# A change to a kernel

A Trainium2 kernel in raw Bass. Each change is traced through the code before it is run; then its result is given, and at the end why.

## The inputs

From the reference program:

~~~python
D_MODEL = 1024
BATCH = 1
SEQ = 256
DEPTH = 2
N_A_LAYERS = DEPTH // 2
N_B_LAYERS = DEPTH - N_A_LAYERS
LRU_WIDTH = 1280
LRU_BLOCK = 256
LRU_HEADS = LRU_WIDTH // LRU_BLOCK
CONV_WIDTH = 4
LRU_C = 8.0
N_HEADS = 8
N_KV_HEADS = 4
HEAD_DIM = 128
KV_GROUP = N_HEADS // N_KV_HEADS
MOBA_BLOCK = 256
MOBA_TOPK = 3
Q_CHUNK = 16
REL_BUCKETS = 32
REL_MAX_DIST = 128
D_FF = -(-8 * D_MODEL // (3 * 256)) * 256
RMS_EPS = 1e-6
NEG_INF = -1e30
DEPTH_2 = 1
GRID_W = 64
NORM_EPS = 1e-6
RWKV_HEADS = 8
RWKV_HEAD = 64
RWKV_W = RWKV_HEADS * RWKV_HEAD
DECAY_LORA = 64
ICLR_LORA = 64
GATE_LORA = 128
VRES_LORA = 32
RWKV_LN_EPS = 64e-5
N_DIR = 2
RWKV_COLS = 3 * RWKV_W + N_DIR * DECAY_LORA + N_DIR * ICLR_LORA + GATE_LORA
POOL_WINDOWS = (2, 4, 8, 16)
POOL_GROUPS = len(POOL_WINDOWS)
POOL_GROUP_W = 128
POOL_W = POOL_GROUPS * POOL_GROUP_W
ATT_HEADS = 8
ATT_KV_HEADS = 2
ATT_GROUP = ATT_HEADS // ATT_KV_HEADS
ATT_HEAD = 64
ATT_W = ATT_HEADS * ATT_HEAD
ROPE_THETA = 10000.0
def setup_inputs(seed=0):
    out = dict(first_inputs(seed))
    for name, value in second_inputs(seed + 1).items():
        if name != "x":
            out[name + "_2"] = value
    return out
def setup_inputs(seed=0):
    import zlib
    import numpy as np
    out = dict(_drawn_inputs(seed))
    spreads = {}
    factors = {'norm_mix': 5.992,
     'norm_ffn': 4.035,
     'lru_b_gates': 8.0,
     'kv_mod_b': 5.261,
     'kv_norm': 8.0,
     'rel_bias': 3.622,
     'rwkv_w2_2': 4.364,
     'rwkv_k_k_2': 3.687,
     'rwkv_ln_w_2': 3.194,
     'rwkv_ln_b_2': 7.976,
     'q_norm_2': 8.0,
     'k_norm_2': 8.0,
     'norm_ffn_2': 2.979}
    for name, (base, spread) in spreads.items():
        noise = np.random.default_rng([zlib.crc32(name.encode()), seed]).standard_normal(out[name].shape)
        drawn = base * np.exp(spread * noise) if base else spread * noise
        out[name] = __import__('jax').numpy.asarray(drawn.astype(out[name].dtype))
    for name, factor in factors.items():
        out[name] = (out[name] * factor).astype(out[name].dtype)
    return out
~~~

## The kernel

This version passes the check below. Parts that the changes do not touch are left out, as marked.

~~~python
import contextlib
import itertools
import math
import numpy as np
import concourse.bass as bass
from concourse import mybir
F32 = mybir.dt.float32
ALU = mybir.AluOpType
ACT = mybir.ActivationFunctionType
AX = mybir.AxisListType.X
P = 128
T = 256
NT = T // P
D = 1024
KD = D // P
LRU = 1280
KL = LRU // P
LRU_HEADS = 5
FF = 2816
KF = FF // P
HEADS, KV_HEADS, HD = 8, 4, 128
BUCKETS, MAX_DIST = 32, 128
NEG = -1e30
RW = 512
KR = RW // P
RWKV_COLS, POOL_W, ATT_COLS, GATE_COLS = 1920, 512, 768, 3072
WINDOWS = (2, 4, 8, 16)
EXPERTS, EFF, CAP = 16, 1024, 32
EPS = 1e-6
LN_EPS = 64e-5
# ... lines 31 to 63 stand in the diff
    return blocks * KD * (n + 1) // n_all - blocks * KD * n // n_all
NTILES = sum(n for _, n in SEGMENTS)
NCHUNKS = NTILES // TPC
assert NTILES % TPC == 0
class Counter:
    def __init__(self, sem):
        self.sem, self.count = sem, 0
# ... lines 71 to 73 left out
class Token:
    def __init__(self, counter, value, loop):
        self.counter, self.value, self.loop = counter, value, loop
# ... lines 77 to 79 left out
class Engine:
    def __init__(self, prog, name, counter):
        self.prog, self.name, self.c = prog, name, counter
        self.ops, self.seen = [], {}
    def wait(self, *toks):
        for t in toks:
            if t is None:
                continue
            if isinstance(t, (list, tuple)):
                self.wait(*t)
                continue
            if isinstance(t, Later):
                self.ops.append(("wait", t, self.prog.loop))
                continue
            key = (id(t.counter), id(t.loop))
            if self.seen.get(key, -1) < t.value:
                self.seen[key] = t.value
                self.ops.append(("wait", t, self.prog.loop))
    def do(self, fn, *toks, counter=None):
        self.wait(*toks)
# ... lines 100 to 103 left out
    def run(self, fn, *toks):
        self.wait(*toks)
        self.ops.append(("op", fn, None))
    def last(self):
        return Token(self.c, self.c.count, self.prog.loop) if self.c.count else None
    def emit(self, e, ops=None, i=None):
        for op in self.ops if ops is None else ops:
            if op[0] == "wait":
                _, t, here = op
                late = isinstance(t, Later)
# ... lines 114 to 121 left out
                e.wait_ge(t.counter.sem, v)
            elif op[0] == "op16":
                op[1](e, i).then_inc(op[2].sem, 16)
            elif op[0] == "op":
                ins = op[1](e, i)
                if op[2] is not None:
                    ins.then_inc(op[2].sem, 1)
# ... lines 129 to 131 left out
class Program:
# ... lines 133 to 137 left out
        self.engines = [self.pe, self.dve, self.act, self.pool]
    def counter(self, name):
        c = Counter(self.ctx.enter_context(self.nc.semaphore(name)))
        self.counters.append(c)
        return c
    def all_join(self):
        last = [e.last() for e in self.engines]
        for e in self.engines:
            e.wait(*last)
# ... lines 147 to 159 left out
        self.feed.tiles = first_tile + n * taken
# ... lines 161 to 163 left out
        for e, (ops, seen) in zip(self.engines, outer):
# ... lines 165 to 170 left out
        self.banks, self.reader, self.at, self.held = banks, [None] * len(banks), 0, set()
    def take(self, hold=False):
        while self.at in self.held:
            self.at = (self.at + 1) % len(self.banks)
        b = self.at
        self.at = (b + 1) % len(self.banks)
        if hold:
            self.held.add(b)
        return b, self.banks[b], self.reader[b]
    def release(self, b, reader):
        self.held.discard(b)
        self.reader[b] = reader
class Feed:
# ... lines 184 to 187 left out
        self.tiles = 0
    def tile(self, n=1):
        k = self.tiles % TPC
        assert k + n <= TPC
        s = self.tiles // TPC % SLOTS
        if k == 0:
            c = self.filled[s]
            c.count += 16
            self.prog.pe.wait(Token(c, c.count, self.prog.loop))
        self.tiles += n
        return self.ring[:, (s * TPC + k) * P:(s * TPC + k + n) * P]
    def ends_chunk(self):
        return self.tiles % TPC == 0
class Arena:
    def __init__(self, t, n):
        self.t, self.n, self.at, self.high = t, n, 0, 0
    def take(self, n):
        a = self.t[:, self.at:self.at + n]
        self.at += n
        self.high = max(self.high, self.at)
        assert self.at <= self.n, (self.at, self.n)
        return a
def tiles(ap, n):
    return ap.rearrange("p (a b) -> p a b", b=n)
def build(nc, weights, packed, x_in, bias_scratch, out):
    with contextlib.ExitStack() as ctx:
        pr = Program(nc, ctx)
        PE, V, A, G = pr.pe, pr.dve, pr.act, pr.pool
        def sbuf(name, n):
            return ctx.enter_context(nc.sbuf_tensor(name, [P, n], F32))
        ring = sbuf("weight_ring", SLOTS * TPC * P)
        pk = sbuf("packed_consts", NCOLS)
        xT_ = sbuf("residual_T", KD * T)
        hT_ = sbuf("normed_T", KD * T)
        mod = sbuf("modulation", 112)
        gain = sbuf("norm_gain", KD)
        silu_c = sbuf("silu_c", KD)
        silu32 = sbuf("silu_c_copies", 32 * KD)
        mod_rows = sbuf("modulation_rows", 512)
        rstd = sbuf("rstd", T)
        table_probe = sbuf("table_probe", 1)
        NAR = (nc.sbuf_bytes_remaining // 4 - 64) if not callable(nc.sbuf_bytes_remaining) else nc.sbuf_bytes_remaining() // 4 - 64
# ... lines 230 to 238 stand in the diff
            a = COLS[name][0] + j
            return pk[:, a:a + n]
        ident, ones, blk = col("ident", 0, P), col("ones", 0, P), col("blk", 0, P)
        for e in pr.engines:
            e.wait(packed_in)
        def mm(out, lhsT, rhs, start, stop, *toks, signal=False, weight=False):
            fn = lambda e, i: e.matmul(out(i) if callable(out) else out, lhsT, rhs(i) if callable(rhs) else rhs,
                                       start=start, stop=stop, skip_group_check=True)
            if weight and feed.ends_chunk():
                return PE.do(fn, *toks, counter=feed.freed)
            if signal:
                return PE.do(fn, *toks)
            PE.run(fn, *toks)
        def flip(out, in_, *toks, signal=True):
            n = in_.shape[0]
            fn = lambda e, i: e.transpose(out, in_, ident[0:n, 0:n])
            if signal:
                return PE.do(fn, *toks)
            PE.run(fn, *toks)
        def r(x, i):
            return x(i) if callable(x) else x
        def tt(eng, out, a, b, op, *toks):
            return eng.do(lambda e, i: e.tensor_tensor(r(out, i), r(a, i), r(b, i), op), *toks)
        def ts(eng, out, a, s1, s2, op0, op1, *toks):
            return eng.do(lambda e, i: e.tensor_scalar(r(out, i), r(a, i), r(s1, i), r(s2, i), op0, op1)
                          if s2 is not None else e.tensor_scalar(r(out, i), r(a, i), r(s1, i), None, op0), *toks)
        def stt(out, a, s, b, op0, op1, *toks):
            return V.do(lambda e, i: e.scalar_tensor_tensor(out=r(out, i), in0=r(a, i), scalar=r(s, i), in1=r(b, i),
                                                           op0=op0, op1=op1), *toks)
        def act(out, in_, f, *toks, **kw):
            return A.do(lambda e, i: e.activation(r(out, i), r(in_, i), f, **{k: r(v, i) for k, v in kw.items()}), *toks)
        def copy(eng, out, in_, *toks):
            if eng is A:
                return act(out, in_, ACT.Copy, *toks)
            if callable(out) or callable(in_):
                return eng.do(lambda e, i: e.tensor_scalar(r(out, i), r(in_, i), 1.0, None, ALU.mult), *toks)
            return eng.do(lambda e, i: e.tensor_copy(out, in_), *toks)
        def recip(out, in_, *toks):
            return V.do(lambda e, i: e.reciprocal(r(out, i), r(in_, i)), *toks)
        def sigmoid(out, in_, *toks, half_bias=None):
            kw = {"scale": 0.5}
            if half_bias is not None:
# ... lines 281 to 283 left out
        def linear(n_tiles, kt, rhs, ready, read):
            for n in range(n_tiles):
                b, bank, before = banks.take()
                for k in range(kt):
                    w = feed.tile()
                    t = mm(bank[:, 0:T], w, rhs(k), k == 0, k == kt - 1, before if k == 0 else None, ready(k),
                           signal=k == kt - 1, weight=True)
                banks.reader[b] = read(n, bank[:, 0:T], t)
            return t
        def linear_steps(n_tiles, kt, rhs, ready, read, b):
            for n in range(n_tiles):
                for k in range(kt):
                    t = mm(banks.banks[b][:, 0:T], feed.tile(), rhs(k), k == 0, k == kt - 1, banks.reader[b] if k == 0 else None,
                           ready(k), signal=k == kt - 1, weight=True)
                    if k == kt - 1:
                        banks.reader[b] = read(n, banks.banks[b][:, 0:T], t)
                    yield
        def squares(*toks):
# ... lines 302 to 309 stand in the diff
            table_used[0] = act(table_probe[:, :], col("one"), ACT.Sqrt, table_used[0])
        table_used = [None]
        def inv_sqrt(buf, src, scale, eps_col, *toks):
            t = act(buf, src, ACT.Sqrt, *toks, scale=scale, bias=col(eps_col))
# ... lines 314 to 326 stand in the diff
            return done
        def linear_residual(kt, rhs, ready, gate):
            sb_, sbank, s_before = banks.take(hold=True)
            pending = []
            def add_square():
                n, q = pending.pop(0)
                return mm(sbank[:, 0:T], ones, hT[:, n, :], n == 0, n == KD - 1, s_before, q, signal=True)
            def read(n, ps, t):
                g = gate if isinstance(gate, float) else gate[:, n:n + 1]
                t = t_new = stt(xT[:, n, :], ps, g, xT[:, n, :], ALU.mult, ALU.add, t)
                pending.append((n, act(hT[:, n, :], xT[:, n, :], ACT.Square, t)))
# ... lines 338 to 344 left out
        def swiglu(h, ready, gate, fill=None):
            arena.at = 0
            hid = tiles(arena.take(KF * T), T)
            sig = [arena.take(T) for _ in range(2)]
            done, free = [], [None, None]
            for f in range(KF):
                bg, gbank, g_before = banks.take()
                bu, ubank, u_before = banks.take()
                for bank, before in ((gbank, g_before), (ubank, u_before)):
                    for k in range(KD):
                        w = feed.tile()
                        t = mm(bank[:, 0:T], w, h[:, k, :], k == 0, k == KD - 1, before, ready[k],
                               signal=k == KD - 1, weight=True)
                    if bank is gbank:
                        tg = t
                s = sig[f % 2]
                t1 = act(s, gbank[:, 0:T], ACT.Tanh, tg, free[f % 2], scale=0.5)
                t1 = stt(s, s, 1.0, gbank[:, 0:T], ALU.add, ALU.mult, t1)
                banks.reader[bg] = t1
                t1 = stt(hid[:, f, :], s, 0.5, ubank[:, 0:T], ALU.mult, ALU.mult, t1, t)
                banks.reader[bu] = free[f % 2] = t1
                done.append(t1)
                if fill:
                    fill(f)
            return linear_residual(KF, lambda k: hid[:, k, :], lambda k: done[k], gate)
        def staggered(n, *stages):
            for i in range(n + max(o for o, _ in stages)):
                for o, f in stages:
# ... lines 373 to 401 stand in the diff
                    t1 = flip(bank[:, c * P:(c + 1) * P], mod_rows[:, c * P:(c + 1) * P], t, before)
                cols = bank[:, :].rearrange("p (c j r) -> p j c r", c=4, j=4)[:, :, :, 0]
# ... lines 404 to 409 stand in the diff
                next(gen)
        steps(mod_blocks(0), KD)
        def mods(layer, j):
            return mod[:, layer * 48 + j * KD:layer * 48 + (j + 1) * KD]
        arena.at = 0
        y_br = arena.take(KL * T)
        XW = T + 3
        xpad = tiles(arena.take(KL * XW), XW)
        xc = arena.take(KL * T)
        rg = arena.take(KL * T)
        ig = arena.take(KL * T)
        aa = arena.take(KL * T)
        gs = [arena.take(T) for _ in range(2)]
        cvec = arena.take(4 * KL)
        t_pad = G.do(lambda e, i: e.memset(xpad[:, :, 0:3], 0.0))
        t = act(cvec[:, 0:KL], col("lambda", 0, KL), ACT.Exp, scale=-1.0)
        t = act(cvec[:, 0:KL], cvec[:, 0:KL], ACT.Ln, t, bias=col("one"))
# ... lines 427 to 433 stand in the diff
            steps(early, mod_steps(n, 2 * KL, 2))
            if n < KL:
                t1 = copy(A, xpad[:, n, 3:XW], ps, t)
                o = xc[:, n * T:(n + 1) * T]
                t2 = ts(V, o, xpad[:, n, 0:T], col("conv_w", n), col("conv_b", n), ALU.mult, ALU.add, t1, t_pad)
                for k in range(1, 4):
                    t2 = stt(o, xpad[:, n, k:k + T], col("conv_w", k * KL + n), o, ALU.mult, ALU.add, t2)
                conv_done.append(t2)
                return t1
            n -= KL
            y, g = y_br[:, n * T:(n + 1) * T], gs[n % 2]
            t1 = copy(A, y, ps, t)
            t2 = tt(G, g, y, y, ALU.mult, t1, gs_free[n % 2])
            t2 = ts(G, g, g, 0.044715, 1.0, ALU.mult, ALU.add, t2)
            t2 = tt(G, g, g, y, ALU.mult, t2)
            t2 = act(g, g, ACT.Tanh, t2, scale=math.sqrt(2.0 / math.pi))
            gs_free[n % 2] = stt(y, g, 1.0, y, ALU.add, ALU.mult, t2)
# ... lines 451 to 457 stand in the diff
            def gate_read(n, ps, t):
                c = 2 * hh + n % 2
                o = slice(c * T, (c + 1) * T)
                if n < 2:
                    t1 = ts(V, rg[:, o], ps, col("b_gates", c), -80.0, ALU.add, ALU.max, t)
                    t_pre["r"] = act(rg[:, o], rg[:, o], ACT.Exp, t1, scale=-1.0)
                    return t1
                t1 = t_pre["i"] = act(ig[:, o], ps, ACT.Tanh, t, t_cv, scale=0.5, bias=cvec[:, 2 * KL + c:2 * KL + c + 1])
                return t1
            steps(later, MH)
# ... lines 468 to 470 left out
            t_ix = stt(ig[:, s], ig[:, s], 1.0, xc[:, s], ALU.add, ALU.mult, t_pre["i"], PE.last())
            for c in (2 * hh, 2 * hh + 1):
                o = slice(c * T, (c + 1) * T)
                act(aa[:, o], rg[:, o], ACT.Exp, t_r, scale=cvec[:, c:c + 1])
                t = act(rg[:, o], rg[:, o], ACT.Tanh, A.last(), scale=cvec[:, KL + c:KL + c + 1])
            t1 = tt(G, xc[:, s], aa[:, s], aa[:, s], ALU.mult, t, t_ix)
            t_w = stt(rg[:, s], xc[:, s], 1.0, rg[:, s], ALU.add, ALU.mult, t1)
        t_a = A.last()
        t_sq = act(rg, rg, ACT.Sqrt, t_w, scale=0.25)
        z_done = []
        for n in range(KL):
# ... lines 482 to 484 left out
            z_done.append(stt(ig[:, s], xc[:, s], 0.5, y_br[:, s], ALU.mult, ALU.mult, t, gelu_done[n]))
        steps(later, 2 * KD - LRU_HEADS * MH)
        sums = linear_residual(KL, lambda k: ig[:, k * T:(k + 1) * T], lambda k: z_done[k], mods(0, 2))
        pr.all_join()
        def ffn(layer, sums, fill=None):
            h = modulated(hT, f"norm_ffn{layer}", mods(layer, 3), mods(layer, 4), sums)
# ... lines 491 to 497 stand in the diff
        QT = tiles(arena.take(HEADS * T), T)
        OT = tiles(arena.take(HEADS * T), T)
        HB = [tiles(arena.take(HEADS * T), T) for _ in range(NT)]
        brow = arena.take(2 * T)[0:HEADS, :]
        b, bank, before = banks.take()
        t = mm(bank[0:HEADS, :], col("rel_bias", 0, HEADS)[0:BUCKETS + 1, :], col("onehot", 0, 2 * T)[0:BUCKETS + 1, :],
               True, True, before, signal=True)
        banks.reader[b] = copy(A, brow, bank[0:HEADS, :], t)
        A.wait(A.last())
        s_bias_w.count = 16
        A.ops.append(("op16", lambda e, i: e.dma_start(bias_scratch, brow), s_bias_w))
        A.wait(Token(s_bias_w, 16, None))
        t_hb = []
        for m in range(NT):
            src = bass.AP(tensor=bias_scratch.tensor, offset=m * P, ap=[[1, P], [2 * T, HEADS], [1, T]])
            s_bias_r[m].count = 16
            A.ops.append(("op16", lambda e, i, src=src, m=m: e.dma_start(HB[m], src), s_bias_r[m]))
            t_hb.append(Token(s_bias_r[m], 16, None))
        kvT = tiles(arena.take(KD * T), T)
        h = modulated(kvT, "kv_norm", mod[:, 96:96 + KD], mod[:, 96 + KD:112], sums)
        stt(gain[:, :], mods(1, 1), 1.0, col("norm_mix1", 0, KD), ALU.add, ALU.mult, V.last())
        tg = V.last()
        hq = []
        for k in range(KD):
            tk = stt(hT[:, k, :], xT[:, k, :], gain[:, k:k + 1], rstd[:, 0:T], ALU.mult, ALU.mult, tg)
# ... lines 523 to 529 left out
        banks.reader[b0] = copy(A, VV[:, 0, :], v0[:, :], t0)
        banks.reader[b1] = copy(V, VV[:, 1, :], v1[:, :], t1)
# ... lines 532 to 538 left out
        items = [(hd, m) for hd in range(HEADS) for m in range(NT)]
        t_exp, t_pt, p_free, pt_free, t_o = {}, {}, {}, {}, [None] * HEADS
        def scores(i):
# ... lines 542 to 544 left out
            t = mm(bank[:, 0:nk], QT[:, hd, m * P:(m + 1) * P], KT[:, hd // 2, 0:nk], True, True, before, t_q[hd], t_kv, signal=True)
            pb, st = pbuf[i % NBUF][:, 0:nk], stat[i % NBUF]
            t = banks.reader[b] = stt(pb, bank[:, 0:nk], SC, HB[m][:, hd, T - nk:T][:, ::-1], ALU.mult, ALU.add, t, t_hb[m],
# ... lines 548 to 550 left out
        def to_keys(i):
            hd, m = items[i]
# ... lines 553 to 560 left out
            t_pt[i] = banks.reader[b] = copy(A, pt[:, 0:nk], bank[:, 0:nk], t1, pt_free.get(i - NBUF))
        def values(i):
            hd, m = items[i]
            pt = ptb[i % NBUF]
            b, bank, before = banks.take()
            for kt in range(m + 1):
                t = mm(bank[:, 0:P], VV[:, kt, hd // 2 * HD:(hd // 2 + 1) * HD], pt[:, kt * P:(kt + 1) * P], kt == 0, kt == m,
# ... lines 568 to 579 stand in the diff
        ycT = arena.take(KR * T)
        keep = arena.at
        arena.at = KR * T
        raw = arena.take(15 * T)
        TW = T + 2
# ... lines 585 to 588 left out
        t = tt(V, mid, col("shift_prev", 0, 15), col("shift_next", 0, 15), ALU.add)
        t_mid = ts(V, mid, mid, -1.0, 1.0, ALU.mult, ALU.add, t)
        st_free = [t_z, t_z]
        def shift_read(n, ps, t):
            st = stage[n % 2]
            t1 = copy(A, st[:, 1:T + 1], ps, t, st_free[n % 2])
            o = raw[:, n * T:(n + 1) * T]
            t2 = ts(V, o, st[:, 1:T + 1], mid[:, n:n + 1], None, ALU.mult, None, t1, t_mid)
            t2 = stt(o, st[:, 0:T], col("shift_prev", n), o, ALU.mult, ALU.add, t2)
            st_free[n % 2] = stt(o, st[:, 2:T + 2], col("shift_next", n), o, ALU.mult, ALU.add, t2)
            return t1
        linear(15, KD, lambda k: hT[:, k, :], lambda k: h[k], shift_read)
        pr.all_join()
        rT, kT_, vT = raw[:, 0:KR * T], raw[:, KR * T:2 * KR * T], raw[:, 2 * KR * T:3 * KR * T]
        wd, ad, gd = [raw[:, (12 + j) * T:(13 + j) * T] for j in range(3)]
        half0 = arena.take(4 * KR)
# ... lines 605 to 628 left out
        V.wait(t_one)
        ym, y2, bo = [arena.take(T) for _ in range(3)]
        zero = col("zero").to_broadcast([P, P])
# ... lines 632 to 635 left out
        B = banks.banks
# ... lines 637 to 677 left out
        def fill(n):
            for _ in range(min(n, left[0])):
                next(filler)
                left[0] -= 1
        def tile(s, d):
            return s if d == 0 else 1 - s
        def bank(b):
            return B[b], banks.reader[b]
        def prepare(ct, un):
            sl = slice(ct * T, (ct + 1) * T)
            k_, r_, v_ = kT_[:, sl], rT[:, sl], vT[:, sl]
            if ct >= 1:
                A.wait(units[(ct - 1) % 2].t_ops)
            if ct >= 2:
                for e in (V, A):
                    e.wait(tail_done[ct - 2])
# ... lines 694 to 709 left out
            for d in range(2):
# ... lines 711 to 742 left out
                last = []
# ... lines 744 to 768 left out
        def finish(ct, un):
            sl = slice(ct * T, (ct + 1) * T)
# ... lines 771 to 779 left out
            for s in range(2):
# ... lines 781 to 792 left out
                for d in range(2):
                    for hh in range(2):
                        c = slice(d * P + 64 * hh, d * P + 64 * hh + 64)
                        t1 = mm(bU[:, c], un.XT[s][:, (2 * d + hh) * P:(2 * d + hh + 1) * P], Rb[:, c], True, True, t_R, un.t_x, before,
                                signal=True)
# ... lines 798 to 848 left out
        def invert(un, others):
# ... lines 850 to 901 left out
            while others:
                between()
        for _ in prepare(0, units[0]):
            fill(FIRST)
        tail = iter(())
        for ct in range(KR):
            un = units[ct % 2]
            ahead = prepare(ct + 1, units[(ct + 1) % 2]) if ct + 1 < KR else iter(())
            invert(un, [tail, ahead])
            tail = finish(ct, un)
        for _ in tail:
            fill(LAST)
        fill(left[0])
        pr.all_join()
        left[0] = (24 - n_early) * KD + 2 * KD * KR
        arena.at = keep
        mg = tiles(arena.take(KD * T), T)
        part = [arena.take(T) for _ in range(2)]
        asq, arot = arena.take(5 * T), arena.take(5 * T)
        arstd = arena.take(3 * 5 * T)
        kz = [[arena.take(T) for _ in range(2)] for _ in range(2)]
        vtok = arena.take(NT * P)
        qk_gain = arena.take(2)
        ts(V, qk_gain[:, 0:1], col("q_norm"), 64 ** -0.5, None, ALU.mult, None)
# ... lines 926 to 932 stand in the diff
                b, bank, before = banks.take(hold=True)
                stat_banks.append((b, bank))
            t = mm(bank[:, n % 2 * T:(n % 2 + 1) * T], blk, asq[:, n * T:(n + 1) * T], True, True, t_s[n], before, signal=True)
            if n % 2 or n == 4:
# ... lines 937 to 943 stand in the diff
        t = tt(V, w, y, y, ALU.mult, t)
        t = tt(V, w, w, z, ALU.mult, t)
        t = ts(V, w, w, -0.5, 1.5, ALU.mult, ALU.add, t)
# ... lines 947 to 952 stand in the diff
            banks.reader[b] = tt(V, arot[:, n * T:(n + 1) * T], bank[:, 0:T], col("sin", 0, T), ALU.mult, t)
        fill(AN)
        t_rot = V.last()
        t = tt(V, tiles(att_[:, 0:5 * T], T), tiles(att_[:, 0:5 * T], T), col("cos", 0, T).unsqueeze(1).to_broadcast([P, 5, T]),
# ... lines 957 to 959 left out
        b, bank, before = banks.take()
        t = mm(bank[:, 0:T], col("half", 0, P), kT, True, True, t_rope, before, signal=True)
# ... lines 962 to 965 left out
        fill(4)
        b, bank, before = banks.take()
        for m in range(NT):
            t = flip(bank[:, m * P:(m + 1) * P], att[:, 5, m * P:(m + 1) * P], t_att[5], before)
        t_vt = banks.reader[b] = copy(A, vtok, bank[:, 0:T], t)
        s1, s2 = arena.take(PW), arena.take(PW)
        pooled = tiles(arena.take(4 * T), T)
# ... lines 973 to 988 left out
        items = [(hd, m) for hd in range(8) for m in range(NT)]
# ... lines 990 to 1007 left out
        def values2(i):
            hd, m = items[i]
# ... lines 1010 to 1012 left out
            for kt in range(NT):
                t = mm(o, vtok[:, kt * P + 64 * g:kt * P + 64 * g + 64], pt[:, kt * P:(kt + 1) * P], kt == 0, kt == NT - 1,
                       t_pt[i], t_vt, before, signal=True)
# ... lines 1016 to 1019 left out
        def pool_product(i):
            if i % 2 == 0:
                g = i // 2
                b, bank, before = banks.take()
                t1 = mm(bank[:, 0:T], col("pool_w", g * P, P), pooled[:, g, :], True, True, t_pooled[g], before, signal=True)
                banks.reader[b] = act(ybT[:, g * T:(g + 1) * T], bank[:, 0:T], ACT.Copy, t1, scale=col("pool_scale", g))
                t_yb.append(banks.reader[b])
        staggered(len(items), (0, scores2), (0, lambda i: pool_product(i) if i < 2 * KR else None), (0, lambda i: fill(A1)),
                  (2, to_keys2), (2, lambda i: fill(A2)), (3, values2))
        fill(left[0])
        banks.release(FILL, banks.reader[FILL])
        pr.all_join()
        linear(*branch(ycT, 2, lambda k: None))
        sums = linear_residual(KD, lambda k: mg[:, k, :], lambda k: m_done[k], 0.5)
# ... lines 1034 to 1040 stand in the diff
        work = arena.at
        aff = arena.take(NT * EXPERTS)
        st = arena.take(4 * NT)
        affT = arena.take(T)[0:EXPERTS, :]
        wk = arena.take(T)[0:EXPERTS, :]
# ... lines 1046 to 1049 left out
        for m in range(NT):
            for q in range(2):
                b, bank, before = banks.take()
                for c in range(4):
                    t = flip(bank[:, c * P:(c + 1) * P], hT[:, 4 * q + c, m * P:(m + 1) * P], before, h[-1])
                banks.reader[b] = copy(A, htok[:, m, q * 512:(q + 1) * 512], bank[:, :], t)
        t_ht = A.last()
        for m in range(NT):
            b, bank, before = banks.take()
            for k in range(KD):
                t = mm(bank[:, 0:EXPERTS], hT[:, k, m * P:(m + 1) * P], col("router", k * EXPERTS, EXPERTS), k == 0, k == KD - 1,
                       before, signal=k == KD - 1)
# ... lines 1062 to 1067 left out
        b, bank, before = banks.take()
# ... lines 1069 to 1072 left out
        for _ in range(CAP // 8):
# ... lines 1074 to 1076 left out
        t = V.do(lambda e, i: e.tensor_tensor_scan(ps_, mk, col("zero")[0:EXPERTS, :].to_broadcast([EXPERTS, T]), 0.0, ALU.add, ALU.add), t_mk)
        t = tt(V, ps_, ps_, mk, ALU.mult, t)
        t = ts(V, ps_, ps_, -1.0, None, ALU.add, None, t)
        b, bank, before = banks.take()
# ... lines 1081 to 1083 left out
        iota = col("iota", 0, CAP).unsqueeze(1).to_broadcast([P, EXPERTS, CAP])
# ... lines 1085 to 1091 left out
        for k in range(KD):
            b, bank, before = banks.take()
            for m in range(NT):
                t = mm(bank[:, :], htok[:, m, k * P:(k + 1) * P], sel[:, m * 512:(m + 1) * 512], m == 0, m == NT - 1,
                       before, t2, t_ht, signal=m == NT - 1)
            banks.reader[b] = copy(A if k % 2 else V, xall[:, k * 512:(k + 1) * 512], bank[:, :], t)
        pr.all_join()
        arena.at = work
# ... lines 1100 to 1102 left out
        bG, bU, bT, bY, acc = B[0], B[1], B[2], B[3], B[4:8]
# ... lines 1104 to 1110 left out
        with pr.repeat(EXPERTS):
            mix_before, up_before, hidT_before, ye_before = Later(), Later(), Later(), Later()
            t_x = ts(V, tiles(xg, CAP), lambda i: xv[:, :, bass.ds(i * CAP, CAP)], 1.0, None, ALU.mult, None, up_before)
            for m in range(NT):
                t_g4 = ts(V, g4[:, m * P:(m + 1) * P].rearrange("p (j c) -> p j c", j=4),
                          lambda i, m=m: gv[:, m:m + 1, bass.ds(i * CAP, CAP)].to_broadcast([P, 4, CAP]),
                          1.0, None, ALU.mult, None)
            def quarters(bank, lhs, ready, before):
                for k in range(KD):
                    for j in range(4):
                        w = feed.tile(2)
                        t = mm(bank[32 * j:32 * j + 32, 0:QW], lhs(k), w, k == 0, k == KD - 1, ready, before if (k, j) == (0, 0) else None,
                               signal=(k, j) == (KD - 1, 3), weight=True)
                return t
            t_gate = quarters(bG, lambda k: xg[:, k * CAP:(k + 1) * CAP], t_x, hidT_before)
            for m in range(NT):
                t = flip(bT[:, m * P:(m + 1) * P], g4[:, m * P:(m + 1) * P], t_g4, ye_before)
            t_comb = copy(A, comb, bT[:, 0:T], t, mix_before)
            t1 = act(act_, bG[:, 0:QW], ACT.Tanh, t_gate, scale=0.5)
            t_up = up_before.tok = quarters(bU, lambda k: xg[:, k * CAP:(k + 1) * CAP], None, None)
            t1 = stt(act_, act_, 1.0, bG[:, 0:QW], ALU.add, ALU.mult, t1)
            t_hid = stt(hid, act_, 0.5, bU[:, 0:QW], ALU.mult, ALU.mult, t1, t_up)
            for a in range(2):
                t = flip(bT[:, a * P:(a + 1) * P], hid[:, a * P:(a + 1) * P], t_hid, t_comb)
            t_hT = hidT_before.tok = copy(V, hidT, bT[:, 0:T], t)
            t_y = quarters(bY, lambda k: hidT[:, (k % 2) * P + (k // 2) * 32:(k % 2) * P + (k // 2) * 32 + 32], t_hT, None)
            t_ye = ye_before.tok = copy(V, ye, bY[:, 0:QW], t_y)
            for j in range(4):
                for a in range(2):
# ... lines 1140 to 1164 stand in the diff
            for s in range(SLOTS):
                fill(s, s)
            full = NCHUNKS // SLOTS
            with sp.Fori(1, full) as i:
                for s in range(SLOTS):
                    sp.wait_ge(feed.freed.sem, i * SLOTS + (s + 1 - SLOTS))
                    fill(i * SLOTS + s, s)
# ... lines 1172 to 1180 stand in the diff
        @block.vector
        def _(e):
            V.emit(e)
        @block.scalar
        def _(e):
            A.emit(e)
        @block.gpsimd
        def _(e):
            G.emit(e)
def bucket_of(dist):
    dist = np.maximum(dist, 0)
    d = np.maximum(dist, 1).astype(np.float32)
    half = BUCKETS // 2
    large = half + (np.log(d / np.float32(half)) / np.float32(math.log(MAX_DIST / half)) * np.float32(BUCKETS - half)).astype(np.int32)
    return np.where(dist < half, dist, np.minimum(large, BUCKETS - 1))
def constants():
# ... lines 1197 to 1199 left out
    c["ident"], c["ones"] = eye, np.ones((P, P), np.float32)
    c["blk"] = (p[:, None] // 64 == p[None, :] // 64).astype(np.float32)
    c["pair"] = eye[p ^ 1]
    c["half"] = eye[p ^ 64]
    c["eps"], c["ln_eps"] = np.full((P, 1), EPS, np.float32), np.full((P, 1), LN_EPS, np.float32)
    c["zero"], c["one"] = np.zeros((P, 1), np.float32), np.ones((P, 1), np.float32)
    c["iota"] = np.tile(np.arange(CAP, dtype=np.float32), (P, 1))
# ... lines 1207 to 1228 left out
def pack_columns(x):
    pk = np.zeros((P, NCOLS), np.float32)
    def put(name, a, at=0):
        s = COLS[name][0] + at
        pk[:a.shape[0], s:s + a.shape[1]] = a
    def vec(name, v, at=0):
# ... lines 1235 to 1255 left out
    for n, a in constants().items():
        put(n, a)
    return pk
def pack_weights(x):
    out = np.empty((NTILES, P, P), np.float32)
    at = 0
# ... lines 1262 to 1264 left out
    def put(a):
        nonlocal at
        a = a.reshape(-1, P, P) if a.ndim > 3 else a
        out[at:at + len(a)] = a
        at += len(a)
    def by_n(w):
        put(grid(w).transpose(1, 0, 2, 3))
    mods = [grid(x["mod_w"][0]), grid(x["mod_w"][1]), grid(x["kv_mod_w"])]
    mods = np.concatenate(mods, 1)
    def mod_blocks(*bs):
        for b in bs:
            for k in range(KD):
                put(mods[k, 16 * b:16 * b + 16])
                yield
    def steps(gen, n):
# ... lines 1280 to 1286 stand in the diff
        steps(early, mod_steps(n, 2 * KL, 2))
    for h in range(LRU_HEADS):
        steps(later, MH)
        by_n(x["lru_w_gates"][0, h])
    steps(later, 2 * KD - LRU_HEADS * MH)
    by_n(x["lru_w_out"][0])
    def ffn(l):
        gate, up = grid(x["ffn_w_gate"][l]), grid(x["ffn_w_up"][l])
        for f in range(KF):
# ... lines 1296 to 1308 stand in the diff
    by_n(w[:, RWKV_COLS + POOL_W:RWKV_COLS + POOL_W + ATT_COLS])
    by_n(w[:, RWKV_COLS:RWKV_COLS + POOL_W])
    gates = grid(w[:, RWKV_COLS + POOL_W + ATT_COLS:])
    br = [grid(x[f"w_branch_{n}_2"][0]) for n in ("rwkv", "pool", "attn")]
    for n in range(KD):
# ... lines 1314 to 1318 left out
    by_n(x["w_out_2"][0])
# ... lines 1320 to 1322 left out
    assert at == NTILES
    return np.ascontiguousarray(out.reshape(NCHUNKS, TPC, P, P).transpose(0, 2, 1, 3)).reshape(NCHUNKS, P, TPC * P)
def kernel(**inputs):
    import concourse.bacc as bacc
    from concourse.bass_utils import run_bass_kernel_spmd
    x = {k: np.asarray(v) for k, v in inputs.items()}
    arrays = {"weights": pack_weights(x), "packed": pack_columns(x), "x": np.ascontiguousarray(x["x"][0])}
    nc = bacc.Bacc("TRN2", target_bir_lowering=False, num_devices=1)
    aps = {n: nc.dram_tensor(n, a.shape, F32, kind="ExternalInput").ap() for n, a in arrays.items()}
    scratch = nc.dram_tensor("bias_by_distance", (HEADS, 2 * T), F32, kind="Internal").ap()
    out = nc.dram_tensor("out", (1, T, D), F32, kind="ExternalOutput").ap()
    build(nc, aps["weights"], aps["packed"], aps["x"], scratch, out)
    return run_bass_kernel_spmd(nc, [arrays], core_ids=[0]).results[0]["out"]
~~~

## The check

Each version is built for the chip and then run in the instruction-level simulator with its race detector on. The run must end, and the outputs must be finite and agree with the reference within bounds. A version can fail by a data race, a semaphore race, a deadlock, NaN or inf, wrong values, a read of memory that it has not written, or a refusal by the build. The simulator fills memory that was never written with NaN and refuses most reads of bytes that still belong to an earlier tile. The race detector takes semaphore waits and drains, with what follows from them, as order. Queue order serves between TensorE's matmuls and transposes, except in the row-tile case below; on another engine it does not order a compute instruction's write after an earlier compute instruction's read, whatever the distance. It also counts as data races, when nothing orders them, two engines on one PSUM bank and 32-partition quadrant, reads included; two matmuls from different row tiles of one tiling mode into one bank and quadrant; and two Pool instructions in which different Q7 cores both read or both write the same 16 partitions, the cores being counted from each operand's start partition. A wait on an engine's compute instruction covers its earlier compute instructions. Most reads of SBUF or PSUM bytes last written under another tensor's name are refused, padding included.

## Change 1, to the kernel above

~~~diff
--- before.py
+++ after.py
@@ -31,33 +31,35 @@
 SLOTS = 6
 TPC = 16
 FIRST, LAST = 3, 2
-MH = 2
+MH = 1
 START, EVERY = 6, 3
 AN, A1, A2 = 20, 4, 4
 LEVELS = 7
 def columns():
-    sizes = [
+    early = [
         ("c", KD), ("mod_b", 112), ("norm_mix0", KD), ("norm_mix1", KD), ("norm_ffn0", KD), ("norm_ffn1", KD),
         ("kv_norm", KD), ("final_norm", KD), ("conv_w", 4 * KL), ("conv_b", KL), ("b_gates", 2 * KL),
-        ("lambda", KL), ("norm_mix_2", KD), ("shift_prev", 15), ("shift_next", 15), ("w0", 2 * KR),
+        ("lambda", KL), ("eps", 1), ("ln_eps", 1), ("zero", 1), ("one", 1), ("ident", P), ("ones", P),
+    ]
+    late = [
+        ("norm_mix_2", KD), ("shift_prev", 15), ("shift_next", 15), ("w0", 2 * KR),
         ("a0", 2 * KR), ("k_k", KR), ("k_a", KR), ("r_k", KR), ("ln_w", KR), ("ln_b", KR), ("pool_scale", KR),
         ("q_norm", 1), ("k_norm", 1), ("norm_ffn_2", KD), ("norm_final", KD), ("rel_bias", HEADS),
         ("w2", RW), ("a2", RW), ("g2", RW), ("pool_w", 4 * P), ("router", KD * EXPERTS),
-        ("eps", 1), ("ln_eps", 1), ("zero", 1), ("one", 1), ("iota", CAP),
-        ("ident", P), ("ones", P), ("blk", P), ("pair", P), ("half", P),
+        ("iota", CAP), ("blk", P), ("pair", P), ("half", P),
         ("cos", T), ("sin", T), ("inv_cnt", 4 * T), ("onehot", 2 * T),
         ("strict", 2 * P), ("incl", 2 * P), ("level", LEVELS * P),
     ]
     at, out = 0, {}
-    for name, n in sizes:
+    for name, n in early + late:
         out[name] = (at, n)
         at += n
-    return out, at
-COLS, NCOLS = columns()
+    return out, at, sum(n for _, n in early)
+COLS, NCOLS, NEARLY = columns()
 SEGMENTS = [
     ("mods_0", 16 * KD), ("lru_in_mods_1_2", (20 + 32) * KD), ("lru_gates_mods_3_4", LRU_HEADS * 8 + 32 * KD), ("lru_out", KD * KL),
-    ("ffn0_gu_mods_5_6", (2 * KF + 32) * KD), ("ffn0_down", KD * KF), ("k", KV_HEADS * KD), ("v", KV_HEADS * KD),
-    ("q", HEADS * KD), ("o", KD * HEADS), ("ffn1_gu", 2 * KF * KD), ("ffn1_down", KD * KF),
+    ("ffn0_gu_mods_6", (2 * KF + 16) * KD), ("ffn0_down", KD * KF), ("k", KV_HEADS * KD), ("v", KV_HEADS * KD),
+    ("q", HEADS * KD), ("mods_5", 16 * KD), ("o", KD * HEADS), ("ffn1_gu", 2 * KF * KD), ("ffn1_down", KD * KF),
     ("in2_main", 25 * KD), ("gates", 24 * KD), ("branches", 24 * KR), ("out2", KD * KD), ("experts", EXPERTS * 3 * KD * KD),
 ]
 def mod_steps(n, n_all, blocks):
@@ -230,9 +232,9 @@
         arena = Arena(sbuf("arena", NAR), NAR)
         banks = Banks([ctx.enter_context(nc.psum_tensor(f"bank{b}", [P, 512], F32)) for b in range(8)])
         feed = pr.feed = Feed(pr, ring)
-        s_in, s_x, s_bias_w, s_out = [pr.counter(n) for n in ("in", "x_in", "bias_w", "out")]
+        s_in, s_late, s_x, s_bias_w, s_out = [pr.counter(n) for n in ("in", "late_in", "x_in", "bias_w", "out")]
         s_bias_r = [pr.counter(f"bias_r{m}") for m in range(NT)]
-        packed_in = Token(s_in, 16, None)
+        packed_in, late_in = Token(s_in, 16, None), Token(s_late, 16, None)
         x_loaded = Token(s_x, 16, None)
         xT, hT = tiles(xT_[:, :], T), tiles(hT_[:, :], T)
         def col(name, j=0, n=1):
@@ -302,8 +304,9 @@
             b, bank, before = banks.take(hold=True)
             load_sqrt_table()
             for k in range(KD):
-                q = act(hT[:, k, :], xT[:, k, :], ACT.Square, *toks) if k % 2 else \
-                    tt(V, hT[:, k, :], xT[:, k, :], xT[:, k, :], ALU.mult, *toks)
+                x_ready = toks[k]
+                q = act(hT[:, k, :], xT[:, k, :], ACT.Square, x_ready) if k % 2 else \
+                    tt(V, hT[:, k, :], xT[:, k, :], xT[:, k, :], ALU.mult, x_ready)
                 t = mm(bank[:, 0:T], ones, hT[:, k, :], k == 0, k == KD - 1, before, q, signal=k == KD - 1)
             return b, t
         def load_sqrt_table():
@@ -314,13 +317,13 @@
             return t, recip(buf, buf, t)
         def modulated(dst, g_name, shift, scale, sums):
             b, t = sums
-            tg = stt(gain[:, :], scale, 1.0, col(g_name, 0, KD), ALU.add, ALU.mult, PE.last()) if scale is not None else \
-                copy(V, gain[:, :], col(g_name, 0, KD))
-            t_src, t = inv_sqrt(rstd[:, :], banks.banks[b][:, 0:T], 1.0 / D, "eps", t, tg)
+            g = col(g_name, 0, KD) if scale is None else gain
+            tg = None if scale is None else stt(gain[:, :], scale, 1.0, col(g_name, 0, KD), ALU.add, ALU.mult, V.last())
+            t_src, t = inv_sqrt(rstd[:, :], banks.banks[b][:, 0:T], 1.0 / D, "eps", t, V.last())
             banks.release(b, t_src)
             done = []
             for k in range(KD):
-                tk = stt(dst[:, k, :], xT[:, k, :], gain[:, k:k + 1], rstd[:, 0:T], ALU.mult, ALU.mult, t, tg)
+                tk = stt(dst[:, k, :], xT[:, k, :], g[:, k:k + 1], rstd[:, 0:T], ALU.mult, ALU.mult, t, tg)
                 if shift is not None:
                     tk = act(dst[:, k, :], dst[:, k, :], ACT.Identity, tk, bias=shift[:, k:k + 1])
                 done.append(tk)
@@ -373,29 +376,25 @@
                     if 0 <= i - o < n:
                         f(i - o)
         xin = tiles(arena.take(NT * D), D)
+        t_xT = []
         for c0 in range(0, KD, 2):
             b, bank, before = banks.take()
             for c in (c0, c0 + 1):
                 for m in range(NT):
                     t = flip(bank[:, (c - c0) * T + m * P:(c - c0) * T + (m + 1) * P], xin[:, m, c * P:(c + 1) * P],
                              x_loaded, before)
-            banks.reader[b] = t_xT = copy(V, xT_[:, c0 * T:(c0 + 2) * T], bank[:, :], t)
+            banks.reader[b] = copy(V, xT_[:, c0 * T:(c0 + 2) * T], bank[:, :], t)
+            t_xT += 2 * [banks.reader[b]]
         t = sigmoid(silu_c[:, :], col("c", 0, KD))
         t = tt(V, silu_c[:, :], silu_c[:, :], col("c", 0, KD), ALU.mult, t)
         wide = silu_c[:, :].unsqueeze(2).to_broadcast([P, KD, 32])
         t_silu = copy(V, tiles(silu32[:, :], 32), wide, t)
         PE.wait(t_silu)
         def mod_blocks(*blocks):
-            for b in blocks:
-                bk, bank, before = banks.take(hold=True)
-                for k in range(KD):
-                    for j in range(4):
-                        w = feed.tile(4)
-                        t = mm(bank[32 * j:32 * j + 32, :], silu32[:, 32 * k:32 * k + 32], w, k == 0, k == KD - 1,
-                               before, signal=(k, j) == (KD - 1, 3), weight=True)
-                    if k < KD - 1:
-                        yield
-                t = copy(A, mod_rows[:, :], bank[:, :], t, V.last())
+            ends = []
+            def rows_to_columns():
+                b, bk, bank, t = ends.pop(0)
+                t = copy(A, mod_rows[:, :], bank[:, :], t, PE.last())
                 banks.release(bk, t)
                 bk, bank, before = banks.take()
                 for c in range(4):
@@ -404,6 +403,21 @@
                 pick = lambda ap: ap.rearrange("p (j c) -> p j c", j=4)
                 banks.reader[bk] = tt(V, pick(mod[:, 16 * b:16 * b + 16]), cols, pick(col("mod_b", 16 * b, 16)), ALU.add, t1)
                 V.wait(V.last())
+            for b in blocks:
+                bk, bank, before = banks.take(hold=True)
+                for k in range(KD):
+                    for j in range(4):
+                        w = feed.tile(4)
+                        t = mm(bank[32 * j:32 * j + 32, :], silu32[:, 32 * k:32 * k + 32], w, k == 0, k == KD - 1,
+                               before, signal=(k, j) == (KD - 1, 3), weight=True)
+                    if k == KD // 2 and ends:
+                        rows_to_columns()
+                    if k < KD - 1:
+                        yield
+                ends.append((b, bk, bank, t))
+                if b in (6, blocks[-1]):
+                    while ends:
+                        rows_to_columns()
                 yield
         def steps(gen, n):
             for _ in range(n):
@@ -427,7 +441,7 @@
         ts(V, cvec[:, 2 * KL:3 * KL], col("b_gates", KL, KL), 0.5, None, ALU.mult, None)
         t = ts(V, cvec[:, KL:2 * KL], cvec[:, 0:KL], 8.0, None, ALU.mult, None, t)
         t_cv = ts(V, cvec[:, 0:KL], cvec[:, 0:KL], -8.0, None, ALU.mult, None, t)
-        h = modulated(hT, "norm_mix0", mods(0, 0), mods(0, 1), squares(t_xT))
+        h = modulated(hT, "norm_mix0", mods(0, 0), mods(0, 1), squares(*t_xT))
         conv_done, gelu_done, gs_free = [], [], [None, None]
         early = mod_blocks(1, 2)
         def lru_in_read(n, ps, t):
@@ -451,7 +465,9 @@
             gelu_done.append(gs_free[n % 2])
             return t1
         linear(2 * KL, KD, lambda k: hT[:, k, :], lambda k: h[k], lru_in_read)
-        later = mod_blocks(3, 4, 5, 6)
+        s_late.count = 16
+        A.ops.append(("op16", lambda e, i: e.dma_start(pk[:, NEARLY:NCOLS], packed[:, NEARLY:NCOLS]), s_late))
+        later = mod_blocks(3, 4, 6, 5)
         for hh in range(LRU_HEADS):
             s = slice(2 * hh * T, (2 * hh + 2) * T)
             t_pre = {}
@@ -491,7 +507,9 @@
             sums = swiglu(hT, h, mods(layer, 5), fill)
             pr.all_join()
             return sums
-        sums = ffn(0, sums, lambda f: steps(later, mod_steps(f, KF, 2)))
+        sums = ffn(0, sums, lambda f: steps(later, mod_steps(f, KF, 1)))
+        for e in pr.engines:
+            e.wait(late_in)
         arena.at = 0
         KT = tiles(arena.take(KV_HEADS * T), T)
         VV = tiles(arena.take(NT * KV_HEADS * HD), KV_HEADS * HD)
@@ -568,12 +586,13 @@
                        t_pt[i], before, signal=True)
             pt_free[i] = t
             t_o[hd] = banks.reader[b] = copy(V, OT[:, hd, m * P:(m + 1) * P], bank[:, 0:P], t)
-        staggered(len(items), (0, scores), (2, to_keys), (3, values))
+        staggered(len(items), (0, scores), (2, to_keys), (3, values),
+                  (3, lambda i: steps(later, 1) if i % 2 else None))
         sums = linear_residual(HEADS, lambda k: OT[:, k, :], lambda k: t_o[k], mods(1, 2))
         pr.all_join()
         sums = ffn(1, sums)
         t = modulated(xT, "final_norm", None, None, sums)
-        h = modulated(hT, "norm_mix_2", None, None, squares(t))
+        h = modulated(hT, "norm_mix_2", None, None, squares(*t))
         arena.at = 0
         yaT = arena.take(KR * T)
         ybT = arena.take(KR * T)
@@ -926,7 +945,6 @@
         copy(V, qk_gain[:, 1:2], col("k_norm"))
         t_kz0 = [G.do(lambda e, i, z=kz[g][hh]: e.memset(z, 0.0)) for g in range(2) for hh in range(2)]
         t_s = [tt(V, asq[:, n * T:(n + 1) * T], att[:, n, :], att[:, n, :], ALU.mult, t_att[n]) for n in range(5)]
-        fill(8)
         stat_banks = []
         for n in range(5):
             if n % 2 == 0:
@@ -937,7 +955,6 @@
                 c0, c1 = n // 2 * 2 * T, (n + 1) * T
                 t = ts(V, arstd[:, 5 * T + c0:5 * T + c1], bank[:, 0:c1 - c0], 1.0 / 64, EPS, ALU.mult, ALU.add, t)
                 banks.release(b, t)
-        fill(2 * AN)
         y, z, w = [arstd[:, j * 5 * T:(j + 1) * 5 * T] for j in range(3)]
         t = act(y, z, ACT.Ln, t)
         t = act(y, y, ACT.Exp, t, scale=-0.5)
@@ -947,6 +964,7 @@
         t = tt(V, y, y, w, ALU.mult, t)
         t1 = stt(att_[:, 0:4 * T], att_[:, 0:4 * T], qk_gain[:, 0:1], y[:, 0:4 * T], ALU.mult, ALU.mult, t)
         t1 = stt(att[:, 4, :], att[:, 4, :], qk_gain[:, 1:2], y[:, 4 * T:5 * T], ALU.mult, ALU.mult, t)
+        fill(2 * AN)
         for n in range(5):
             b, bank, before = banks.take()
             t = mm(bank[:, 0:T], col("pair", 0, P), att[:, n, :], True, True, t1, before, signal=True)
@@ -1034,7 +1052,8 @@
         pr.all_join()
         h = modulated(hT, "norm_ffn_2", None, None, sums)
         arena.at = 0
-        htok = tiles(arena.take(NT * D), D)
+        htok_ = arena.take(NT * D)
+        htok = tiles(htok_, D)
         sel = arena.take(NT * EXPERTS * CAP)
         gsel = arena.take(NT * EXPERTS * CAP)
         xall = arena.take(KD * EXPERTS * CAP)
@@ -1140,25 +1159,27 @@
                     t = mm(acc[j][:, a * T:(a + 1) * T], ye[32 * j:32 * j + 32, a * P:(a + 1) * P], comb[32 * j:32 * j + 32, :],
                            False, False, t_ye, t_comb, signal=(j, a) == (3, 1))
             mix_before.tok = t
+        t_x2 = []
         for j in range(4):
             sl = xT_[:, 2 * j * T:(2 * j + 2) * T]
-            t_x2 = tt(V, sl, acc[j][:, :], sl, ALU.add, t)
-        pr.all_join()
-        h = modulated(hT, "norm_final", None, None, squares(t_x2))
-        arena.at = 0
-        res = tiles(arena.take(NT * D), D)
+            t_x2 += 2 * [tt(V, sl, acc[j][:, :], sl, ALU.add, t)]
+        for b in range(8):
+            banks.reader[b] = V.last()
+        h = modulated(hT, "norm_final", None, None, squares(*t_x2))
+        res = tiles(htok_, D)
+        t_res = [[] for _ in range(NT)]
         for m in range(NT):
             for q in range(2):
                 b, bank, before = banks.take()
                 for c in range(4):
                     t = flip(bank[:, c * P:(c + 1) * P], hT[:, 4 * q + c, m * P:(m + 1) * P], before, h[4 * q + c])
-                banks.reader[b] = copy(V, res[:, m, q * 512:(q + 1) * 512], bank[:, :], t)
-        t_res = V.last()
+                banks.reader[b] = copy(V if q else A, res[:, m, q * 512:(q + 1) * 512], bank[:, :], t)
+                t_res[m].append(banks.reader[b])
         assert feed.tiles == NTILES, (feed.tiles, NTILES)
         block = ctx.enter_context(nc.Block())
         @block.sync
         def _(sp):
-            sp.dma_start(pk[:, :], packed).then_inc(s_in.sem, 16)
+            sp.dma_start(pk[:, 0:NEARLY], packed[:, 0:NEARLY]).then_inc(s_in.sem, 16)
             sp.dma_start(xin, x_in.rearrange("(m p) d -> p m d", p=P)).then_inc(s_x.sem, 16)
             def fill(c, s):
                 sp.dma_start(ring[:, s * TPC * P:(s + 1) * TPC * P], weights[c]).then_inc(feed.filled[s].sem, 16)
@@ -1172,9 +1193,11 @@
             for c in range(full * SLOTS, NCHUNKS):
                 sp.wait_ge(feed.freed.sem, c - SLOTS + 1)
                 fill(c, c % SLOTS)
-            sp.wait_ge(t_res.counter.sem, t_res.value)
-            sp.dma_start(out.rearrange("o (m p) d -> p (o m) d", p=P), res).then_inc(s_out.sem, 16)
-            sp.wait_ge(s_out.sem, 16)
+            for m in range(NT):
+                for t in t_res[m]:
+                    sp.wait_ge(t.counter.sem, t.value)
+                sp.dma_start(out[0, m * P:(m + 1) * P, :], res[:, m, :]).then_inc(s_out.sem, 16)
+            sp.wait_ge(s_out.sem, 16 * NT)
         @block.tensor
         def _(e):
             PE.emit(e)
@@ -1280,7 +1303,7 @@
         for _ in range(n):
             next(gen)
     steps(mod_blocks(0), KD)
-    early, later = mod_blocks(1, 2), mod_blocks(3, 4, 5, 6)
+    early, later = mod_blocks(1, 2), mod_blocks(3, 4, 6, 5)
     w = grid(x["lru_w_in"][0])
     for n in range(2 * KL):
         put(w[:, (n + KL) % (2 * KL)])
@@ -1296,13 +1319,15 @@
             put(gate[:, f])
             put(up[:, f])
             if l == 0:
-                steps(later, mod_steps(f, KF, 2))
+                steps(later, mod_steps(f, KF, 1))
         by_n(x["ffn_w_down"][l])
     ffn(0)
     kv = x["w_kv"]
     by_n(kv[:, :512])
     put(grid(kv[:, 512:]))
-    by_n(x["attn_w_q"][0]); by_n(x["attn_w_o"][0])
+    by_n(x["attn_w_q"][0])
+    steps(later, KD)
+    by_n(x["attn_w_o"][0])
     ffn(1)
     w = x["w_in_2"][0]
     by_n(w[:, :RWKV_COLS])
~~~

### Trace

1. The diff, in order.
- Constants: `MH` goes 2 to 1; `columns()` splits into `early` and `late` and returns `NEARLY`; `SEGMENTS` moves modulation block 5 to after `q`.
- New semaphore `s_late` and token `late_in`.
- `squares` indexes `toks[k]`.
- `modulated`: no gain copy when there is no scale, `V.last()` replaces `PE.last()`.
- `t_xT` becomes a list.
- `mod_blocks`: the row-to-column part lags by half a block.
- Late `pk` DMA on the A queue; `later` order 3, 4, 6, 5; ffn0 takes one block, attention takes block 5.
- `fill(8)` removed, `fill(2 * AN)` moved.
- Tail: `all_join` removed, `res` laid on `htok_`, copies on A and V, two output DMAs.
- Host packing follows.

2. Columns. `pk[:, 0:NEARLY]` is loaded by sync under `s_in`, `pk[:, NEARLY:NCOLS]` by A under `s_late`, so all columns are written once. Does any read before the `late_in` wait touch a late column? Printed uses up to ffn0: `c`, `mod_b`, `ident`, `ones`, `one`, `eps`, `norm_mix0`, `lambda`, `b_gates`, `conv_w`, `conv_b`, `norm_ffn0`. All are early. `blk` is only sliced there; its first printed matmul comes in the last attention. `rel_bias` and `onehot` are read after `for e in pr.engines: e.wait(late_in)`. The wait value 16 is the full increment of one DMA on its own semaphore, which the Trainium skill's DMA page gives as the sign that all the data landed. The unprinted LRU lines are taken to use no late column.

3. Tile counts. ffn0 loses 16*KD = 128 tiles, `mods_5` adds 128, so `NTILES` is unchanged. Steps of `later`: 4 blocks * 8 = 32. LRU uses 5*1 + (16-5) = 16, which is blocks 3 and 4. ffn0 uses `mod_steps(f, 22, 1)`, summing to 8; at f=21 it is 8-7 = 1. Attention runs `steps(later, 1)` for odd i of 16 items: 8. Total 32. The host emits the same sequence: 3 and 4, then 6 in ffn0, then `steps(later, KD)` between q and o. The printed scores code uses `t_q[hd]`; the q product itself is left out, and nothing printed interleaves it with the new stage. `feed.tile(4)`: every segment before is a multiple of 8 tiles, so k is 0, 4, 8 or 12 and k+4 <= 16.

4. When is each modulation column ready? Block 0 ends with `b in (6, blocks[-1])`, so it flushes before norm_mix0. Block 1 flushes at k=4 of block 2, block 2 at its end: ready for `mods(0,2)` to `mods(0,5)`. Block 3 flushes in block 4. Block 4 flushes at k=4 of block 6 in ffn0: columns 64..79, used as `mods(1,2)` after attention. Block 6 (96..111) flushes in its eighth step, before kv_norm. Block 5 (80..95) flushes at i=15 of attention, before `ffn(1)` reads `mods(1,4)`. Every consumer follows.

5. `mod_rows` reuse. A writes it with `copy(A, mod_rows[:, :], bank[:, :], t, PE.last())`. Can it overwrite rows that earlier flips still read? Flips default to `signal=True`, so they count on `PE.c`, and `PE.last()` taken later covers them even when weight matmuls signal on `feed.freed`. The finished block's `t` is whichever token its last matmul returned, so the accumulator read is ordered too. After the flips `tt(V, ...)` waits t1, then `V.wait(V.last())` makes `mod` safe for V; the A bias reads follow a V token.

6. Banks. A finished block stays held until its copy, so up to two modulation banks are held, plus one from `linear_residual`. Block 4's bank stays held over the LRU output and the join, and is released in ffn0. `take` skips held banks; with at least five left, an inner call during a `read` cannot wrap back to the bank whose reader is not yet set. `banks.release(bk, t)` leaves A's copy as the next writer's wait. Each of these waits names an instruction traced earlier, which rules out a cycle.

7. `modulated`. The gain write follows V's reads through `V.last()`. With no scale, `g[:, k:k+1]` is a [P,1] slice of `pk`, legal as a scalar. `rstd` is rewritten by A after `t, V.last()`, covering every V reader, including final_norm followed at once by norm_mix_2. Was the dropped `PE.last()` protecting hT? The sum's PE token `t` reaches the scaling through Sqrt and reciprocal, and comes after the reads of hT. In-place final_norm returns eight tokens; `squares(*t)` takes one per k. `t_xT` and `t_x2` hold 4*2 = 8 as well, index k matching columns k*T.

8. Fills. `fill(n)` takes `min(n, left[0])` and a closing `fill(left[0])` remains, so the order and total stand. Eight fewer early steps only delay weight use. Across the moved call, `act(y, z, ACT.Ln, t)` uses the last `ts` token and the pair products use `t1`; `fill` does not rebind them.

9. Tail without the join. `tt(V, sl, acc[j], sl, ALU.add, t)` waits the last mix matmul. That matmul waits `t_ye` and `t_comb`; `t_ye` follows `t_y`, then hidT, then `t_hid`, and that one the A tanh. So bG, bU, bT, bY have no live reader when V adds. `banks.reader[b] = V.last()` is set after the fourth add, so a PE write into any bank, acc included, waits for all four reads. hT was last read by PE before the loop, where `all_join` stands. A's odd squares wait their V add.

10. `res`. `htok_` is the first take after `arena.at = 0`, the bytes 0..2047 that the old `res` used. Its PE readers, the xall products, precede the `all_join`, and `work` lies above it. Element shapes match. For m, q=0 goes to A and q=1 to V, disjoint 512-column halves, both with legal PSUM reads. Flips wait `before` and `h[4*q+c]`. Four banks plus the released squares bank stay within eight.

11. Output. Sync waits both tokens of `t_res[m]`, one on A's counter and one on V's. The old code waited V's value after the same loop directly; A is another of `self.engines`, and the repeat's count lines are left out. `out[0, m*P:(m+1)*P, :]` is [128,1024], as is `res[:, m, :]`. The two DMAs share `s_out`, yet the only wait is 32, which needs both, so the shared-semaphore hazard that the Trainium skill's DMA page warns of does not arise.

12. Weighing. No traced place leaves an access unordered, a column unwritten or a tile misplaced. The riskiest new access is PE reusing the expert banks after the removed join, closed by `banks.reader[b] = V.last()` behind the mix matmul's chain. Next is the lagged `mod_rows` copy, closed by `PE.last()`. Residual doubt sits in unprinted lines: LRU column use, the q product, and loop counts. The forecast is a pass.

Verdict before the run: it passes the check (chance of passing: 89 in 100).

### Result

The version passed the check.

## Why change 1 passed

A near version failed with a data race:

~~~text
RaceCondition: Single-core race (core 0)
WRITE(norm_gain) without proper synchronization with prior op READ(norm_gain) which is DVE instruction #391, but this WRITE is only synchronized with DVE instructions through #390.
[cut]
~~~

From that version to this one:

~~~diff
--- before.py
+++ after.py
@@ -318,11 +318,11 @@
         def modulated(dst, g_name, shift, scale, sums):
             b, t = sums
-            tg = stt(gain[:, :], scale, 1.0, col(g_name, 0, KD), ALU.add, ALU.mult, PE.last()) if scale is not None else \
-                copy(V, gain[:, :], col(g_name, 0, KD))
-            t_src, t = inv_sqrt(rstd[:, :], banks.banks[b][:, 0:T], 1.0 / D, "eps", t, tg)
+            g = col(g_name, 0, KD) if scale is None else gain
+            tg = None if scale is None else stt(gain[:, :], scale, 1.0, col(g_name, 0, KD), ALU.add, ALU.mult, V.last())
+            t_src, t = inv_sqrt(rstd[:, :], banks.banks[b][:, 0:T], 1.0 / D, "eps", t, V.last())
             banks.release(b, t_src)
             done = []
             for k in range(KD):
-                tk = stt(dst[:, k, :], xT[:, k, :], gain[:, k:k + 1], rstd[:, 0:T], ALU.mult, ALU.mult, t, tg)
+                tk = stt(dst[:, k, :], xT[:, k, :], g[:, k:k + 1], rstd[:, 0:T], ALU.mult, ALU.mult, t, tg)
                 if shift is not None:
                     tk = act(dst[:, k, :], dst[:, k, :], ACT.Identity, tk, bias=shift[:, k:k + 1])
~~~

The easiest place to break is `modulated(xT, "final_norm", ...)` followed at once by `modulated(hT, "norm_mix_2", None, None, squares(*t))`, with no join between. In the near version the first call's eight scalings on V read `gain`. Since `squares` now waits `toks[k]` only, V's even squares wait for scalings 0, 2, 4 and 6; scaling 7 is waited for by A alone. Before, `squares(t)` passed the whole list and V waited for all eight.

In the near version, norm_mix_2 then ran `copy(V, gain[:, :], col(g_name, 0, KD))` with no token. The message fits exactly: a WRITE of `norm_gain` ordered only through #390 while #391 reads it. Likely #390 is scaling 6 and #391 scaling 7; the message gives no source line, but the other rewrites of `gain` follow an `all_join` or carry `V.last()`.

The passing version removes the write: `g = col(g_name, 0, KD) if scale is None else gain` reads the packed column directly. Where a scale exists, the write waits `V.last()`, and so does the Sqrt that rewrites `rstd`. The deciding rule is the check's: queue order on an engine other than TensorE does not order a compute instruction's write after an earlier compute instruction's read.

On a chip. No chip run of this version is shown, and a pass in the simulator leaves that open.

The trace in hindsight. Step 7 decided it: the gain write "follows V's reads through V.last()", and with no scale there is no write. It did not set down that per-k waits leave V synchronized only through scaling 6, so the removed copy was never shown to be the danger; step 12 ranked the expert banks as riskiest instead. One detail is false and did not bear on the verdict: step 10's "bytes 0..2047" are float32 columns 0..2047 of the arena, that is bytes 0..8191 of each partition. Step 2's "comes in the last attention" holds only for the first printed `blk` matmul: the left-out RWKV lines hold earlier ones, still after the `late_in` wait. Its LRU column use, step 3's q product and step 11's loop counts rest on left-out lines. The pass settles those doubts for the simulator.

To carry over. When a wait on a whole list of tokens is narrowed to one token per slice, check every later write on that engine to a buffer the listed instructions read, since the last slice's read may now be waited for only on another engine.
